# A change to a kernel

A Trainium2 kernel in raw Bass. Each change is traced through the code before it is run; then its result is given, and at the end why.

## The inputs

From the reference program:

~~~python
D_MODEL = 1024
BATCH = 1
SEQ = 1024
DEPTH = 1
GLA_HEADS = 4
GLA_DK = 64
GLA_DV = 128
GLA_RANK = 16
GLA_TAU = 16.0
GLA_CHUNK = 16
DIFF_HEADS = 4
DIFF_DH = 64
DIFF_DV = 2 * DIFF_DH
Q_BLOCK = 128
ALIBI_MAX_BIAS = 8.0
D_FF = 2816
EPS = 1e-6
N_BRANCH = 2
N_MOD = 9
GLA_KW = GLA_HEADS * GLA_DK
GLA_VW = GLA_HEADS * GLA_DV
DIFF_QW = DIFF_HEADS * 2 * DIFF_DH
DIFF_VW = DIFF_HEADS * DIFF_DV
IN_SIZES = (GLA_KW, GLA_KW, GLA_VW, GLA_VW, GLA_RANK, DIFF_QW, DIFF_QW, DIFF_VW, N_BRANCH * D_MODEL)
IN_COLS = GLA_KW * 2 + GLA_VW * 2 + GLA_RANK + DIFF_QW * 2 + DIFF_VW + N_BRANCH * D_MODEL
kernel_name = "hybrid_gla_diffattn_macaron_adaln"
_drawn_inputs = setup_inputs
def setup_inputs(seed: int = 0) -> dict:
    key = jax.random.key(seed)
    ks = jax.random.split(key, 24)
    L, D = DEPTH, D_MODEL
    nrm = jax.random.normal
    def gain(k, n):
        return 1.0 + 0.02 * nrm(k, (L, n), jnp.float32)
    return {
        "x": nrm(ks[0], (BATCH, SEQ, D), jnp.float32),
        "c": nrm(ks[1], (BATCH, D), jnp.float32),
        "w_ada": nrm(ks[2], (L, D, N_MOD * D), jnp.float32) * (0.5 * D ** -0.5),
        "b_ada": 0.02 * nrm(ks[3], (L, N_MOD * D), jnp.float32),
        "ffn1_norm": gain(ks[4], D),
        "ffn1_w_in": nrm(ks[5], (L, D, 2 * D_FF), jnp.float32) * D ** -0.5,
        "ffn1_w_out": nrm(ks[6], (L, D_FF, D), jnp.float32) * D_FF ** -0.5,
        "mix_norm": gain(ks[7], D),
        "w_in": nrm(ks[8], (L, D, IN_COLS), jnp.float32) * D ** -0.5,
        "gla_alpha_w2": nrm(ks[9], (L, GLA_RANK, GLA_KW), jnp.float32) * GLA_RANK ** -0.5,
        "gla_alpha_b": 0.1 * nrm(ks[10], (L, GLA_KW), jnp.float32),
        "gla_head_norm": gain(ks[11], GLA_DV),
        "diff_lq1": 0.1 * nrm(ks[12], (L, DIFF_DH), jnp.float32),
        "diff_lk1": 0.1 * nrm(ks[13], (L, DIFF_DH), jnp.float32),
        "diff_lq2": 0.1 * nrm(ks[14], (L, DIFF_DH), jnp.float32),
        "diff_lk2": 0.1 * nrm(ks[15], (L, DIFF_DH), jnp.float32),
        "diff_head_norm": gain(ks[16], DIFF_DV),
        "w_branch_a": nrm(ks[17], (L, GLA_VW, D), jnp.float32) * GLA_VW ** -0.5,
        "w_branch_b": nrm(ks[18], (L, DIFF_VW, D), jnp.float32) * DIFF_VW ** -0.5,
        "w_out": nrm(ks[19], (L, D, D), jnp.float32) * D ** -0.5,
        "ffn2_norm": gain(ks[20], D),
        "ffn2_w_in": nrm(ks[21], (L, D, 2 * D_FF), jnp.float32) * D ** -0.5,
        "ffn2_w_out": nrm(ks[22], (L, D_FF, D), jnp.float32) * D_FF ** -0.5,
        "final_norm": 1.0 + 0.02 * nrm(ks[23], (D,), jnp.float32),
    }
def setup_inputs(seed=0):
    import zlib
    import numpy as np
    out = dict(_drawn_inputs(seed))
    spreads = {}
    factors = {'b_ada': 2.951,
     'ffn1_norm': 8.0,
     'mix_norm': 8.0,
     'gla_alpha_b': 8.0,
     'gla_head_norm': 23.342,
     'diff_lq1': 7.387,
     'diff_lk1': 3.125,
     'diff_lq2': 64.0,
     'diff_lk2': 6.233,
     'diff_head_norm': 64.0,
     'ffn2_norm': 30.442,
     'final_norm': 8.42}
    for name, (base, spread) in spreads.items():
        noise = np.random.default_rng([zlib.crc32(name.encode()), seed]).standard_normal(out[name].shape)
        drawn = base * np.exp(spread * noise) if base else spread * noise
        out[name] = __import__('jax').numpy.asarray(drawn.astype(out[name].dtype))
    for name, factor in factors.items():
        out[name] = (out[name] * factor).astype(out[name].dtype)
    return out
~~~

## The kernel

This version passes the check below. Parts that the changes do not touch are left out, as marked.

~~~python
import numpy as np
import concourse.bass as bass
from concourse import mybir
from contextlib import ExitStack
import itertools
F32 = mybir.dt.float32
F32R = mybir.dt.float32r
I32 = mybir.dt.int32
ALU = mybir.AluOpType
ACT = mybir.ActivationFunctionType
AX = mybir.AxisListType
P = 128
D = 1024
S = 1024
KT = D // P
TT = S // P
HALF = S // 2
D_FF = 2816
FT = D_FF // P
PAIRS = FT // 2
# ... lines 21 to 24 left out
SLOTS = 3
HS_SLOTS = 2 * SLOTS
TILE_HS = 7 * (FT - CLASSIC)
DOWN_STEPS = 7 * PAIRS
FFN_HS = 8 + TILE_HS + DOWN_STEPS
GLA_H, GLA_DK, GLA_DV, GLA_RANK, GLA_TAU = 4, 64, 128, 16, 16.0
DIFF_H, DIFF_DH, DIFF_DV, ALIBI = 4, 64, 128, 8.0
# ... lines 32 to 42 left out
U_GA, U_GQ, U_GK, U_GV = 0, 1, 3, 5
U_HEAD, U_BRANCH = 9, 25
U_OUT = U_BRANCH + 12
MIX_UNITS = U_OUT + KT
EARLY = 3
_order = [("gate", 0, m) for m in range(EARLY)] + [("w", 0, 0), ("gate", 0, 3), ("w", 0, 1)]
_order += [("w", _br, _i) for _br in range(2) for _i in range(0 if _br else 2, 4)]
BRANCH_UNIT = {what: U_BRANCH + n for n, what in enumerate(_order)}
MB = 0
GATES = [(0, m) for m in range(EARLY + 1, KT)] + [(1, m) for m in range(KT)]
# ... lines 53 to 62 left out
READS = 4 * 7
# ... lines 64 to 70 left out
def build_program(nc, a, out):
    ctx = ExitStack()
    with ctx:
        def sb(name, shape, dt=F32):
            return ctx.enter_context(nc.sbuf_tensor(name, shape, dt))
        def sem(name):
            return ctx.enter_context(nc.semaphore(name))
        ident = sb("ident", [P, P])
        ones = sb("ones", [P, P])
# ... lines 80 to 83 left out
        gate_c = sb("gate_c", [P, 2, KT])
        dsh = sb("dsh", [P, 2, 4])
        c_act = sb("c_act", [P, KT])
        eps_c = sb("eps_c", [P, 1])
# ... lines 88 to 92 left out
        rs_col = sb("rs_col", [P, 4])
# ... lines 94 to 104 left out
        def at(st_, name, shape, dt=F32):
            return st_.enter_context(nc.sbuf_tensor(name, shape, dt))
        FRONT = 18 * 1024
# ... lines 108 to 138 left out
        with stage() as st_:
            at(st_, "pad_x", [P, 8 * 1024 // 4])
            x_op = at(st_, "x_op", [P, 3, 2, HALF], F32R)
# ... lines 142 to 149 left out
            s2_b = at(st_, "s2_b", [P, 4, HALF])
        with stage() as st_:
# ... lines 152 to 158 stand in the diff
            unm = at(st_, "unm", [P, 4, 4, HALF])
        with stage() as st_:
# ... lines 161 to 169 left out
        def sm(name, shape, dt=F32):
            return at(mixer_stage, name, shape, dt)
        far = sm("far", [P, 9 * S])
        rar = sm("rar", [P, 8 * S], F32R)
        u_hi = sm("u_hi", [P, 2, KT, HALF], F32R)
        u_lo = sm("u_lo", [P, 2, KT, HALF], F32R)
        ffn_sq = [bufs[:, j, :] for j in (2, 3)]
        mix_sq = [far[:, j * HALF:(j + 1) * HALF] for j in (0, 1)]
        sq_b = [ffn_sq, mix_sq, ffn_sq, ffn_sq]
# ... lines 179 to 185 stand in the diff
        def un_place(n, hf, k):
            return (unm if n == 1 else unf)[:, hf + 2 * (k // 4), k % 4, :]
# ... lines 188 to 226 left out
        ssq = sm("ssq", [P, 4])
# ... lines 228 to 230 left out
        mx = sm("mx", [P, 2, 2, 2])
        nmx = sm("nmx", [P, 2, 2])
        lsum = sm("lsum", [P, 2, 2])
        rec = sm("rec", [P, 2, 2])
# ... lines 235 to 248 stand in the diff
        ps = [ctx.enter_context(nc.psum_tensor(f"ps{i}", [P, HALF], F32)) for i in range(8)]
        def fm(name):
# ... lines 251 to 253 left out
        vec_t = sem("vec_t")
# ... lines 255 to 258 left out
        h_act = sem("h_act")
        ada_in = [sem(f"ada_in{j}") for j in range(KT)]
# ... lines 261 to 266 stand in the diff
        gate_low, GATE_LOW = root_ready, TT
        gate_used, GATE_USED = x_t, 4 * TT
# ... lines 269 to 277 left out
        hs_ready = sem("hs_ready")
        hs_used = sem("hs_used")
# ... lines 280 to 295 left out
        unit_done = sem("unit_done")
# ... lines 297 to 299 left out
        ln_ready = sem("ln_ready")
# ... lines 301 to 312 left out
        x_ready = sem("x_ready")
        sum_pool = sem("sum_pool")
        sum_dve = sem("sum_dve")
        acc_done = sem("acc_done")
        y_ready = sem("y_ready")
# ... lines 318 to 383 left out
        zz_ready = sem("zz_ready")
        zhi_ready = sem("zhi_ready")
# ... lines 386 to 398 left out
        y_t = sem("y_t")
        o_ready = sem("o_ready")
# ... lines 401 to 403 left out
        block = ctx.enter_context(nc.Block())
# ... lines 405 to 416 left out
        for hd in range(DIFF_H):
# ... lines 418 to 442 left out
        def unit_count(hd, i):
            if hd < DIFF_H - 1:
                return MB + r_unit(hd) + {1: 1, 6: 2, 7: 4}[i]
            return MB + r_unit(hd) + (i + 1) // 2
        FIRST = [("k", 0), ("k", 1), ("q", 0), ("q", 1)]
        def first_ready(engine, n):
            if n % 2 == 0:
                engine.wait_ge(first_done, n // 2 + 1)
            else:
                engine.wait_ge(unit_done, MB + U_HEAD + n // 2 + 1)
# ... lines 453 to 458 stand in the diff
                engine.wait_ge(h_dve, i // 2 + 1)
# ... lines 460 to 465 left out
        by_product = [(hf, 4 * kg + j) for hf, kg in ((1, 0), (0, 1), (0, 0), (1, 1)) for j in range(4)]
# ... lines 467 to 492 left out
        def half(hf):
            return slice(hf * HALF, (hf + 1) * HALF)
        def tile(t):
            return slice(t * P, (t + 1) * P)
# ... lines 497 to 503 left out
        def k_products(eng, t, c, levels):
            for l in levels:
                e = first_halves(ed[c][:, l * P:(l + 1) * P], l)
                mult = eng.tensor_tensor(e, e, first_halves(gk[c][:, tile(t)], l), ALU.mult)
# ... lines 508 to 518 left out
        def down_hs(f, n):
            return f * FFN_HS + 8 + TILE_HS + n
# ... lines 521 to 529 left out
        def hs_place(n):
            r = ring_of(n)
            return w_hi[:, r // 2, hs_cols(r)], w_lo[:, r // 2, hs_cols(r)]
        def wa_count(n):
            return n // FFN_HS * (TILE_HS + DOWN_STEPS) + n % FFN_HS - 8 + 1
        def down_bank(p):
            return 0 if p % 2 else 4
        def bank_of(t):
            return 0 if t % 2 else 4
        def raw_halves(t):
            gate, up = 2 * t % SLOTS, (2 * t + 1) % SLOTS
# ... lines 541 to 555 left out
        def weight_sum(engine, f, n, odd):
# ... lines 557 to 570 left out
            elif which == Q_S1:
                engine.tensor_tensor(q2, q2, q3, ALU.add).then_inc(done, 1)
# ... lines 573 to 580 left out
        def x_loaded(f, n):
            j = n % 4
            per = (DOWN_STEPS - j + 3) // 4
# ... lines 584 to 586 left out
        def pieces_in(f, t):
            if f == 1:
                return (96 + 4 * (t - CLASSIC), 100 + 4 * (t - CLASSIC)) if t < CLASSIC + 4 else (112, 112)
# ... lines 590 to 596 stand in the diff
            return slice(n % 2 * HALF, (n % 2 + 1) * HALF)
        def ffn_loads(slot):
            return (2 * FT - slot + SLOTS - 1) // SLOTS
        def raw_loads(f, r):
            return f * (ffn_loads(r % SLOTS) + MIX_LOADS) + r // SLOTS + 1
        def mix_loads(u):
            return ffn_loads(u % SLOTS) + u // SLOTS + 1 + (len(GATES) // SLOTS if u >= U_GV else 0)
        def gate_slot(j):
            return (U_GV + j) % SLOTS
        def gate_loads(j):
            slot = gate_slot(j)
# ... lines 608 to 671 left out
        def _(sp):
# ... lines 673 to 741 left out
            def ada_whole(m, k):
                slot = m * KT + k
# ... lines 744 to 791 left out
            W = a["w_in"][0]
            def mix_columns(u, w, c):
                columns(u, w, slice(c, c + P))
# ... lines 795 to 800 left out
            def gate_columns(j):
                br, m = GATES[j]
                gate_raw_free(sp, j)
                c = C_GATE + D * br + P * m
                sp.dma_start(w_raw[:, gate_slot(j), :].rearrange("p (k m) -> p k m", k=KT),
                             W[:, c:c + P].rearrange("(k p) m -> p k m", p=P)).then_inc(w_in_sem[gate_slot(j)], 16)
# ... lines 807 to 811 left out
            def gate_back(i):
# ... lines 813 to 820 stand in the diff
                    for j in range(SLOTS):
                        gate_columns(j)
                    for t in range(GATE_TILES):
                        if t > 0:
                            gates_out(t - 1)
                        for j in (2 * t + SLOTS, 2 * t + SLOTS + 1):
                            if j < len(GATES):
                                gate_columns(j)
                    mix_columns(U_GV, W, c)
                    mix_columns(U_GV + 1, W, starts[u + 1])
                    gates_out(GATE_TILES - 1)
# ... lines 832 to 839 stand in the diff
                    sp.dma_start(w2b[2 * GLA_RANK:2 * GLA_RANK + 1, :], a["gla_alpha_b"]).then_inc(w2_in, 16)
                    sp.dma_start(h_dram, h[:].rearrange("p k s -> p (k s)")).then_inc(spill, 16)
            for (what, br, i), u in BRANCH_UNIT.items():
                if what == "gate":
                    mix_columns(u, W, C_GATE + D * br + P * i)
                else:
                    wb = (a["w_branch_a"][0], a["w_branch_b"][0])[br]
                    n = MB + u
# ... lines 848 to 851 left out
                if (what, br, i) == ("w", 1, 1):
                    sp.wait_ge(unit_done, BRANCH_UNIT["gate", 0, EARLY] + 1)
                    sp.wait_ge(gate_out, GATE_OUT + 16 * len(GATES))
                    for j in range(4):
                        gate_back(j)
# ... lines 857 to 870 stand in the diff
            for t in range(TT):
                if t < 4:
                    sp.wait_ge(o_ready, 4 + t + 1)
                    sp.dma_start(out[0][t * P:(t + 1) * P, :], o_tile[t]).then_inc(o_stored, 16)
                    continue
                c = slice(0 if t < TT - 1 else HALF, D)
                sp.wait_ge(o_ready, 4 + t + 1)
                sp.wait_ge(o_dve, t - 3)
                sp.dma_start(out[0][t * P:(t + 1) * P, c], o_tile[t][:, c]).then_inc(o_stored, 16)
            sp.wait_ge(o_stored, 16 * (TT + 1))
        @block.gpsimd
        def _(pool):
            nc.gpsimd.memset(ident[:], 0.0).then_inc(const_ready, 1)
            nc.gpsimd.memset(ones[:], 1.0).then_inc(const_ready, 1)
            nc.gpsimd.memset(eps_c[:], EPS).then_inc(const_ready, 1)
# ... lines 886 to 916 left out
            def split_unit(u):
                slot = u % SLOTS
                pool.wait_ge(w_in_sem[slot], 16 * mix_loads(u))
                slot_free(pool, u)
                nc.gpsimd.tensor_scalar(w_hi[:, slot, :], w_raw[:, slot, :], 1.0, 0.0,
                                        ALU.mult, ALU.add).then_inc(w_high, 1)
                unit_low(u)
# ... lines 924 to 945 left out
            def adds(n, first=0, last=2 * KT):
                for hf, k in SQUARES[n][first:last]:
                    if k == 0:
                        continue
                    pool.wait_ge(sq_ready, sq_count(n, hf, k))
                    c = add_count(n, hf, k)
                    if k >= 2:
                        pool.wait_ge(sq_used, c - 1)
                    nc.gpsimd.tensor_tensor(rstd[n][hf], rstd[n][hf], sq_b[n][c % 2], ALU.add).then_inc(sq_used, 1)
# ... lines 955 to 962 left out
            def norm(n):
# ... lines 964 to 970 left out
                elif n == 1:
# ... lines 972 to 977 left out
                    split_unit(U_GQ + 1)
                    lows(n, 0, (7,))
# ... lines 980 to 986 stand in the diff
                    lows(n, 0, (1,))
# ... lines 988 to 1089 left out
            for t in range(TT):
                if t % 4 == 0:
                    pool.wait_ge(rstd_ready, t // 4 + 1)
                nc.gpsimd.tensor_scalar(root_diag[:, t, :], ident[:], x_rs[:, t:t + 1], None,
                                        ALU.mult).then_inc(root_ready, 1)
# ... lines 1095 to 1100 stand in the diff
            for t in range(TT):
                if t == 0:
# ... lines 1103 to 1111 left out
            nc.gpsimd.tensor_scalar(bias_b, bias_b, -DIFF_DH ** 0.5 * 2.0 ** (-ALIBI / DIFF_H), 0.0, ALU.mult,
                                    ALU.add).then_inc(bias_ready, 1)
# ... lines 1114 to 1120 left out
        def _(act):
# ... lines 1122 to 1126 left out
            def squares(n, first, last):
                for hf, k in SQUARES[n][first:last]:
                    h_final(n, hf, k)
                    out_ = rstd[n][hf]
                    if (hf, k) in added(n):
                        c = add_count(n, hf, k)
                        if c > 2:
                            act.wait_ge(sq_used, c - 2)
                        out_ = sq_b[n][c % 2]
                    nc.scalar.activation(out_, h[:, k, half(hf)], ACT.Square).then_inc(sq_ready, 1)
            def root(n, hf):
                act.wait_ge(ms_done, 2 * n + hf - 1)
                nc.scalar.activation(root_place(n, hf), ms_bank(n, hf)[:], ACT.Ln, bias=eps_c[:, 0:1],
                                     scale=1.0 / D).then_inc(ln_ready, 1)
                act.wait_ge(ln_ready, 2 * n + hf + 1)
                nc.scalar.activation(root_place(n, hf), root_place(n, hf), ACT.Exp,
                                     scale=-0.5).then_inc(rstd_ready, 1)
# ... lines 1144 to 1365 left out
            def mixer():
# ... lines 1367 to 1410 left out
                def gla_rms(t):
                    n = piece_at["ms", t]
                    act.wait_ge(piece_ready, n + 1)
                    nc.scalar.activation(og_rs, ps[4 + n % 2][:], ACT.Ln, bias=eps_c[:, 0:1],
                                         scale=1.0 / GLA_DV).then_inc(piece_used, 1)
# ... lines 1416 to 1475 left out
                def rms_b(hd, hf):
                    n = 2 * hd + hf
                    act.wait_ge(obsq_ready, 4 * n + 4)
                    nc.scalar.activation(ssq[:], ssq[:], ACT.Ln, bias=eps_c[:, 0:1],
                                         scale=1.0 / DIFF_DV).then_inc(bln_ready, 1)
# ... lines 1481 to 1551 left out
                def high_z(ks):
                    for k in ks:
                        for hf in range(2):
                            act.wait_ge(zz_ready, 2 * KT + 2 * k + hf + 1)
# ... lines 1556 to 1562 stand in the diff
                        high_z(range(KT))
                        break
                    for m in range(EARLY + 1):
                        early = br == 0 and m < EARLY
                        if not early:
                            act.wait_ge(unit_done, MB + BRANCH_UNIT["gate", br, m] + 1)
                        for hf in range(2):
                            n = 2 * KT * br + 2 * m + hf
# ... lines 1571 to 1577 left out
                            else:
                                act.wait_ge(zz_ready, n - 1)
# ... lines 1580 to 1586 left out
            def x_copy(i):
                t, kg = x_group(i)
# ... lines 1589 to 1593 left out
            def x_root(hf):
                tokens = slice(4 * hf, 4 * hf + 4)
                act.wait_ge(sq_ready, 8 * hf + 8)
                nc.scalar.activation(x_rs[:, tokens], x_ss[:, tokens], ACT.Ln, bias=eps_c[:, 0:1],
                                     scale=1.0 / D).then_inc(ln_ready, 1)
                act.wait_ge(ln_ready, hf + 1)
                nc.scalar.activation(x_rs[:, tokens], x_rs[:, tokens], ACT.Exp, scale=-0.5).then_inc(rstd_ready, 1)
            def first_norm():
                act.wait_ge(scale_ready, 1)
                act.wait_ge(h_act, 4 * TT - 4)
                for hf, k in by_half:
                    j = piece(0, hf, k)
                    un = un_place(0, hf, k)
                    if k % 2:
                        nc.scalar.activation(un, un, ACT.Identity, bias=mod[:, k:k + 1],
                                             scale=scale_c[:, 0, k:k + 1]).then_inc(un2_ready, 1)
# ... lines 1610 to 1639 left out
            classic_high(1, 0)
            norm(2)
# ... lines 1642 to 1653 stand in the diff
            for j in range(4):
                act.wait_ge(y_t, 8 + j + 1)
                nc.scalar.activation(o_tile[4 + j][:, half(0)], ps[j][:], ACT.Copy,
                                     scale=rs_col[:, j:j + 1]).then_inc(o_ready, 1)
            act.wait_ge(o_ready, 12)
            act.dma_start(out[0][(TT - 1) * P:S, half(0)], o_tile[TT - 1][:, half(0)]).then_inc(o_stored, 16)
        @block.vector
        def _(dve):
            def chunk(m):
                acc = acc_of(m)
                for k in range(KT):
                    piece_ = ada_full[:, KT * m + k, :]
                    dve.wait_ge(ada_in[m * KT // 2 + k // 2], 32)
                    if k == 0:
                        nc.vector.tensor_scalar(acc, piece_, c_act[:, 0:1], None, ALU.mult).then_inc(ada_used, 1)
                    else:
                        dve.wait_ge(ada_used, KT * m + k)
                        nc.vector.scalar_tensor_tensor(acc, piece_, c_act[:, k:k + 1], acc,
                                                       ALU.mult, ALU.add).then_inc(ada_used, 1)
# ... lines 1673 to 1690 left out
            def scale(n, g):
# ... lines 1692 to 1757 left out
            def adds(n, first, last):
                for hf, k in added(n)[first:last]:
                    c = add_count(n, hf, k)
                    dve.wait_ge(sq_ready, sq_count(n, hf, k))
                    if c > 1:
                        dve.wait_ge(sq_used, c - 1)
                    nc.vector.tensor_tensor(rstd[n][hf], rstd[n][hf], sq_b[n][c % 2], ALU.add).then_inc(sq_used, 1)
# ... lines 1765 to 1840 left out
            def fast_tile(f, t):
# ... lines 1842 to 1871 left out
                dve.wait_ge(hs_used, n + 6)
                nc.vector.tensor_tensor(g0_b, u3_b, ps[b + 3][:], ALU.add).then_inc(tile_step, 1)
                some_pieces(2)
                dve.wait_ge(silu_ready, 2 * (f * FT + t) + 2)
                if t % 2 == 0:
                    dve.wait_ge(hid_out, 16 * (f * DOWN_STEPS + 7 * (t // 2)))
                nc.vector.tensor_tensor(prod_place(t, 0), g0_b, ps[b][:], ALU.mult).then_inc(tile_step, 1)
                dve.wait_ge(hs_used, n + 7)
                nc.vector.tensor_tensor(u2_b, u2_b, ps[b + 2][:], ALU.add).then_inc(tile_step, 1)
                dve.wait_ge(tile_step, step(f, t, C01))
                nc.vector.tensor_tensor(prod_place(t, 1), g1_b, u2_b, ALU.mult).then_inc(tile_step, 1)
                hidden_sums(t, tile_step, step(f, t, PROD1), f if t == LAST else None)
            def reads(f, p):
                mu, hf = ((0, 1), (0, 1), (0, 0), (1, 0), (1, 0), (0, 0), (1, 1))[p]
                dve.wait_ge(hs_used, down_hs(f, (p + 1) * PAIRS))
                dve.wait_ge(acc_done, READS * f + 4 * p)
                for j in range(4):
# ... lines 1889 to 1894 stand in the diff
                    if n > 3:
                        x_low(f, n)
                    if k == 1 and p > 0:
                        reads(f, p - 1)
                    for j, at_step in enumerate(ADD_AT):
                        if at_step == n:
                            adds(2 * f + 1, j, j + 1)
# ... lines 1902 to 1906 left out
                    if f == 1 and 44 <= n < 48:
                        dve.wait_ge(sq_ready, sq_count(3, 1, n - 44))
                        nc.vector.tensor_scalar(h[:, n - 44, half(1)], h[:, n - 44, half(1)], final_gain(n - 44), None,
                                                ALU.mult).then_inc(y_ready, 1)
                    if f == 1 and 60 <= n < 64:
                        nc.vector.tensor_scalar(gain_diag[:, n - 60, :], ident[:], final_gain(4 + n - 60), None,
                                                ALU.mult).then_inc(diag_ready, 1)
# ... lines 1914 to 1952 left out
            def mixer():
# ... lines 1954 to 1992 left out
                def scores(t, c):
# ... lines 1994 to 2001 left out
                    for l in range(LEVELS):
                        for hh in range(2):
                            cols = slice(l * P // 2, (l + 1) * P // 2)
                            dve.wait_ge(chain, n + 2 * l + hh + 1)
                            last = nc.vector.copy_predicated(second_halves(st[:, tile(2 * c + hh)], l),
# ... lines 2007 to 2134 left out
                def low_y(br, j):
                    dve.wait_ge(yhi_ready, 4 * br + j + 1)
                    low_part(y_lo[br][j], (ya if br == 0 else yb)[:, j, :], y_hi[br][j], ylo_ready)
# ... lines 2138 to 2184 left out
                def low_z(ks):
                    for k in ks:
                        for hf in range(2):
# ... lines 2188 to 2197 stand in the diff
                            dve.wait_ge(pa_done, 4 * br + m // 2 + 1)
                        else:
                            dve.wait_ge(unit_done, MB + BRANCH_UNIT["w", br, m // 2] + 1)
                        for hf in range(2):
                            n = 2 * KT * br + 2 * m + hf
                            if (br, m) in GATES:
                                i = GATES.index((br, m))
                                gate_here(dve, i)
                                sig = staged[i][:, half(hf)]
# ... lines 2207 to 2210 left out
                            if br == 0:
                                nc.vector.tensor_tensor(z[m][:, half(hf)], sig, product,
                                                        ALU.mult).then_inc(zz_ready, 1)
                            else:
                                nc.vector.tensor_tensor(sig_b[hf], sig, product, ALU.mult).then_inc(gz_ready, 1)
# ... lines 2216 to 2223 left out
            def x_copy(i):
                t, kg = x_group(i)
# ... lines 2226 to 2240 left out
            for j in range(2):
                nc.vector.tensor_tensor_reduce(out=lamj[:], in0=lamv[0:1, 2 * j, :], in1=lamv[0:1, 2 * j + 1, :],
                                               scale=1.0, scalar=0.0, op0=ALU.mult, op1=ALU.add,
# ... lines 2244 to 2250 left out
            nc.vector.tensor_scalar(lams[:, 5:6], lams[:, 4:5], -LAM_INIT, None, ALU.add).then_inc(lam_ready, 1)
# ... lines 2252 to 2254 left out
            scale(0, "ffn1_norm")
            first_norm()
            ffn(0)
            second_norm()
# ... lines 2259 to 2270 stand in the diff
            def three(out_, w, x, start, stop):
                for q, (i, j) in enumerate(((0, 0), (0, 1), (1, 0))):
                    mm = nc.tensor.matmul(out_, w[i], x[j], start=(start and q == 0), stop=(stop and q == 2))
                return mm
            def mean_square(n, hf):
                pe.wait_ge(sq_used, half_added(n, hf))
                nc.tensor.matmul(ms_bank(n, hf)[:], ones[:], rstd[n][hf], start=True, stop=True).then_inc(ms_done, 1)
# ... lines 2278 to 2281 left out
            def first_units():
                for hf, k in by_half:
# ... lines 2284 to 2294 left out
                    if (hf, k) == (1, KT - 1):
                        mm.then_inc(unit_done, 2)
                    if (hf, k) == (0, 6):
                        mean_square(1, 1)
                    if (hf, k) == (0, KT - 1):
                        pe.wait_ge(w_split, U_GQ + 2)
                        pe.wait_ge(acc_done, READS)
# ... lines 2302 to 2305 left out
                mm.then_inc(unit_done, 1)
            def column_sums(m):
# ... lines 2308 to 2310 left out
                    pe.wait_ge(half_used, 2 * KT * (m - 1))
                acc = acc_of(m)
# ... lines 2313 to 2319 stand in the diff
                        pe.wait_ge(made, first + 2 * k + 2)
                    c = slice(k * P, (k + 1) * P)
                    for w, u in ((w_hi, u_hi), (w_hi, u_lo), (w_lo, u_hi)):
                        for hf in range(2):
# ... lines 2324 to 2329 stand in the diff
                for hf in ((0, 1), (1, 0))[t]:
                    order = [(k, i) for i in range(2) for k in range(KT)]
                    if (t, hf) == (0, 0) or (f, t) == (1, 0):
                        order = [(k, i) for k in range(KT) for i in range(2)]
                    for k, i in order:
                        unit = 2 * t + i
                        pe.wait_ge(hs_ready, (2 if k < 4 else 4) if (f, t) == (0, 0) else f * FFN_HS + 2 * unit + 2)
# ... lines 2337 to 2343 left out
                        if k == KT - 1:
                            if hf == (1, 0)[t]:
                                mm.then_inc(hs_used, 2)
# ... lines 2347 to 2361 left out
            def gate_product(n, block, bank, first):
                pe.wait_ge(gate_low, GATE_LOW + n + 1)
                w_h, w_l = gate_place(n)
# ... lines 2365 to 2400 left out
            def fast_tile(f, t):
# ... lines 2402 to 2426 left out
                pe.wait_ge(tile_step, step(f, t, U3))
# ... lines 2428 to 2436 stand in the diff
                    elif n == PAIRS:
                        pe.wait_ge(tile_step, step(f, LAST, PROD1))
                    elif k == 0:
                        pe.wait_ge(acc_done, READS * f + 4 * (p - 1))
                    pe.wait_ge(hs_ready, down_hs(f, n) + 1)
                    pe.wait_ge(x_ready, f * DOWN_STEPS + n + 1)
                    w_h, w_l = hs_place(down_hs(f, n))
                    for m in range(4):
                        for q, (w, x) in enumerate(((w_h, 0), (w_h, 1), (w_l, 0))):
# ... lines 2446 to 2448 left out
                    mm.then_inc(hs_used, 1)
# ... lines 2450 to 2457 left out
            def mixer():
                first_units()
                pe.wait_ge(low_ready, 2)
                project(U_GK, U_GK % SLOTS, 4).then_inc(unit_done, 1)
                project(U_GK + 1, (U_GK + 1) % SLOTS, 0).then_inc(unit_done, 1)
                for t in range(GATE_TILES):
                    gate_tile(t)
                def turn_v(src, bank, gate):
                    for t in range(TT):
                        mm = nc.tensor.transpose(ps[bank + t // 4][:, tile(t % 4)], src[:, tile(t)], ident[:])
                        if gate and t % 4 == 3:
                            mm.then_inc(v_tr, 1)
                    if not gate:
                        mm.then_inc(v_tr, 1)
# ... lines 2472 to 2478 stand in the diff
                        mm.then_inc(z_done, 1)
                def values_unit(hd):
# ... lines 2481 to 2483 left out
                        pe.wait_ge(gate_step, gate_step_at(GATE_TILES - 1, G_C01))
# ... lines 2485 to 2491 stand in the diff
                        values_unit(hd + 1)
# ... lines 2493 to 2566 left out
                for t in range(TT):
                    for c in range(CT):
                        scores(t, c)
                        if t < TT - 1:
                            after = {1 if t % 2 == 0 and c == 0 else 0: (0,), 2: (1,)}
# ... lines 2572 to 2754 left out
                for hf in range(2):
                    for m in range(LATE, KT):
                        slot = (U_OUT + m) % SLOTS
# ... lines 2758 to 2767 left out
            for i in range(4 * TT):
                t, kg = x_group(i)
# ... lines 2770 to 2772 left out
                if i == 2 * TT:
                    pe.wait_ge(lam_s, 2)
                    nc.tensor.matmul(ps[6][:, 0:2], ones[0:1, :], lams[0:1, 0:2], start=True, stop=True).then_inc(lam_ps, 1)
# ... lines 2776 to 2781 left out
                for k in range(4):
                    out_, block = ps[X_BANK[i % 4]][:, tile(k)], x_tile[t][:, tile(4 * kg + k)]
                    if i < 2 * TT:
                        mm = nc.tensor.transpose(out_, block, ident[:])
                    else:
                        mm = nc.tensor.matmul(out_, block, root_diag[:, t, :], start=True, stop=True)
# ... lines 2788 to 2791 left out
                    column_sums(1)
            pe.wait_ge(h_act, 4 * TT - 4)
# ... lines 2794 to 2821 stand in the diff
         "gla_alpha_w2", "gla_alpha_b", "gla_head_norm", "diff_lq1", "diff_lk1", "diff_lq2", "diff_lk2",
         "diff_head_norm", "w_branch_a", "w_branch_b", "w_out", "ffn2_norm", "ffn2_w_in", "ffn2_w_out",
# ... lines 2824 to 2837 left out
~~~

## The check

Each version is built for the chip and then run in the instruction-level simulator with its race detector on. The run must end, and the outputs must be finite and agree with the reference within bounds. A version can fail by a data race, a semaphore race, a deadlock, NaN or inf, wrong values, a read of memory that it has not written, or a refusal by the build. The simulator fills memory that was never written with NaN and refuses most reads of bytes that still belong to an earlier tile.

## Change 1, to the kernel above

~~~diff
--- before.py
+++ after.py
@@ -152,7 +152,7 @@
             at(st_, "pad_diag", [P, 64 * 1024 // 4])
             gain_diag = at(st_, "gain_diag", [P, 4, P])
         with stage() as st_:
-            at(st_, "pad_out", [P, FRONT // 4])
+            at(st_, "pad_out", [P, 68 * 1024 // 4])
             o_tile = [at(st_, f"o_tile{j}", [P, D])[:] for j in range(8)]
         with stage() as st_:
             at(st_, "pad_unm", [P, 28 * 1024 // 4])
@@ -179,7 +179,9 @@
         ffn_rstd = [bufs[:, j, :] for j in (0, 1)]
         mix_rstd = [far[:, j * HALF:(j + 1) * HALF] for j in (2, 3)]
         rstd = [ffn_rstd, mix_rstd, ffn_rstd, ffn_rstd]
-        keep = sm("keep", [P, 4, HALF])
+        with ExitStack() as st_:
+            keep = at(st_, "keep", [P, 4, HALF])
+        keep_f = sm("keep_f", [P, 4, HALF], F32R)
         ga_w = sm("ga_w", [P, KT, 2 * GLA_RANK], F32R)
         def half_(hf):
             return slice(hf * HALF, (hf + 1) * HALF)
@@ -235,14 +237,16 @@
         ratio = sm("ratio", [P, 2])
         def y_places(places):
             return [y_parts[:, j - 8, :] if j >= 8 else rar[:, j * S:(j + 1) * S] for j in places]
-        y_hi = [y_places((0, 6, 8, 11)), y_places((0, 6, 1, 4))]
-        y_lo = [y_places((2, 7, 9, 10)), y_places((2, 7, 3, 5))]
+        keep_r = keep_f[:].rearrange("p a b -> p (a b)")
+        y_b = [u_hi[:, j, KT - 2:KT, :].rearrange("p a b -> p (a b)") for j in range(2)]
+        y_hi = [y_places((0, 6, 8, 11)), [y_b[0], keep_r[:, 0:S]] + y_places((1, 4))]
+        y_lo = [y_places((2, 7, 9, 10)), [y_b[1], keep_r[:, S:2 * S]] + y_places((3, 5))]
         z = [far[:, j * S:(j + 1) * S] for j in (6, 7, 5, 8, 0, 1, 2, 3)]
         sig_b = [far[:, 4 * S + j * HALF:4 * S + (j + 1) * HALF] for j in range(2)]
         gu2_b, gu3_b, gg0_b, gg1_b, go0_b, go1_b, gs_raw = [h[:, 4 + j // 2, half_(j % 2)] for j in range(7)]
         G_ROW, O_ROW = h[:, 5, :], h[:, 6, :]
         staged = [u_lo[:, j // 4, 2 * (j % 4):2 * (j % 4) + 2, :].rearrange("p a b -> p (a b)").bitcast(F32) for j in range(8)]
-        staged += [staged[0], staged[1]] + [keep[:, 2 * j:2 * j + 2, :].rearrange("p a b -> p (a b)") for j in range(2)]
+        staged += [staged[j] for j in (0, 1, 7, 3)]
         gate_dram = nc.dram_tensor("gate_dram", (len(GATES), P, S), F32).ap()
         h_dram = nc.dram_tensor("h_dram", (P, KT * S), F32).ap()
         hid_dram = nc.dram_tensor("hid_dram", (7, PAIRS, P, HALF), F32).ap()
@@ -261,6 +265,7 @@
         ada_used = sem("ada_used")
         quarter_in, QUARTER_BASE = ada_in[:7], (32, 32, 32, 32, 32, 32, 32)
         quarter_rest = [sem(f"quarter_rest{j}") for j in range(2)]
+        block_done, BLOCK_BASE = vec_t, 1
         h_dve = sem("h_dve")
         gate_high, GATE_HIGH = h_dve, 4
         root_ready = sem("root_ready")
@@ -453,6 +458,7 @@
         def q_scale(hd):
             return 4.0 ** hd
         X_BANK = (0, 1, 4, 5)
+        GAIN_BANK = (5, 6, 7, 4)
         Z_BANK = (2, 3, 6, 7)
         def x_copied(engine, i):
             if i < TT and i % 2:
@@ -590,7 +596,7 @@
             if t < CLASSIC + 4:
                 return ((0, 2), (2, 7), (7, 12), (12, 16))[t - CLASSIC]
             group, r = divmod(t - 3, 3)
-            return (16 * group + 5 * r, 16 * group + (5, 10, 16)[r]) if group < 6 else (96, 96)
+            return (16 * group + 6 * r, 16 * group + (6, 12, 16)[r]) if group < 6 else (96, 96)
         def summed_in(f, t):
             return {6: 8}.get(t) if f == 1 else {6: 2, 9: 3, 12: 4, 15: 5, 18: 6, 21: 7}.get(t)
         def hs_cols(n):
@@ -813,8 +819,9 @@
                 s_, base = gate_in[i % 4]
                 if i >= 4:
                     sp.wait_ge(s_, base + 16 * (i // 4))
-                if i in (8, 9):
-                    sp.wait_ge(zz_ready, 2 * GATES[i - 8][1] + 2)
+                if i >= 8:
+                    br, m = GATES[(0, 1, 7, 3)[i - 8]]
+                    sp.wait_ge(zz_ready, 2 * KT * br + 2 * m + 2)
                 sp.dma_start(staged[i], gate_dram[i]).then_inc(s_, 16)
             for u, c in enumerate(starts):
                 if u == U_GV:
@@ -832,8 +839,10 @@
                     continue
                 if u == U_GV + 1:
                     continue
-                mix_columns(u, W, c)
+                if u != U_GK:
+                    mix_columns(u, W, c)
                 if u == SLOTS - 1:
+                    mix_columns(U_GK, W, starts[U_GK])
                     sp.wait_ge(acc_done, READS)
                     for j in range(2):
                         sp.dma_start(w2b[j * GLA_RANK:(j + 1) * GLA_RANK, :], a["gla_alpha_w2"][0]).then_inc(w2_in, 16)
@@ -857,14 +866,15 @@
                 if (what, br, i) == ("w", 1, 2):
                     for j in range(4, 8):
                         gate_back(j)
-            for j in (8, 10, 11):
-                if j == 10:
-                    mix_columns(U_OUT, a["w_out"][0], 0)
-                    gate_back(9)
-                gate_back(j)
+            gate_back(8)
+            gate_back(9)
+            mix_columns(U_OUT, a["w_out"][0], 0)
+            gate_back(11)
+            sp.wait_ge(unit_done, BRANCH_UNIT["w", 0, 3] + 1)
             sp.wait_ge(yhi_ready, 8)
             sp.wait_ge(ylo_ready, 8)
             sp.dma_start(h[:].rearrange("p k s -> p (k s)"), h_dram).then_inc(h_back, 16)
+            gate_back(10)
             for m in range(1, KT):
                 mix_columns(U_OUT + m, a["w_out"][0], m * P)
             ffn(1)
@@ -980,7 +990,6 @@
                     pool.wait_ge(mod_ready, N_MOD - 1)
                     pool.wait_ge(x_ready, DOWN_STEPS)
                     nc.gpsimd.memset(low, 1.0).then_inc(low_init, 1)
-                    split_unit(U_GK)
                 else:
                     adds(n, 0, 14)
                     classic_low(1, 0)
@@ -1095,6 +1104,7 @@
             norm(0)
             ffn(0)
             norm(1)
+            split_unit(U_GK)
             split_unit(U_GK + 1)
             gates()
             straight(U_GV, U_HEAD + SLOTS - U_GV)
@@ -1556,7 +1566,7 @@
                             copy(u_hi[:, hf, k, :], z[k][:, half(hf)], zhi_ready)
                 for br in range(2):
                     if br == 1:
-                        act.wait_ge(unit_done, MB + BRANCH_UNIT["w", 0, 3] + 1)
+                        act.wait_ge(unit_done, MB + BRANCH_UNIT["gate", 0, EARLY] + 1)
                         act.wait_ge(yb_ready, 2 * DIFF_H)
                         for j in range(4):
                             high_y(1, j)
@@ -1642,12 +1652,12 @@
             ffn(1)
             for i in range(8):
                 kg, t = i // 4, i % 4
-                if i in (2, 3):
-                    squares(3, 8 + 2 * i, 10 + 2 * i)
+                if i in (2, 4):
+                    squares(3, 10 + i, 12 + i)
                 act.wait_ge(y_t, i + 1)
                 nc.scalar.activation(o_tile[t][:, half(kg)], ps[i][:], ACT.Copy).then_inc(o_ready, 1)
             act.wait_ge(ms_done, 6)
-            nc.scalar.activation(rs_col[:], ps[7][:, 0:4], ACT.Ln, bias=eps_c[:, 0:1], scale=1.0 / D).then_inc(ln_ready, 1)
+            nc.scalar.activation(rs_col[:], ps[4][:, 0:4], ACT.Ln, bias=eps_c[:, 0:1], scale=1.0 / D).then_inc(ln_ready, 1)
             act.wait_ge(ln_ready, 8)
             nc.scalar.activation(rs_col[:], rs_col[:], ACT.Exp, scale=-0.5).then_inc(rstd_ready, 1)
             act.wait_ge(rstd_ready, 8)
@@ -1889,6 +1899,14 @@
                     m = 4 * mu + j
                     nc.vector.scalar_tensor_tensor(h[:, m, half(hf)], ps[down_bank(p) + j][:], gate_c[:, f, m:m + 1],
                                                    h[:, m, half(hf)], ALU.mult, ALU.add).then_inc(acc_done, 1)
+            def last_read(j):
+                if j < 3:
+                    dve.wait_ge(block_done, BLOCK_BASE + j + 1)
+                else:
+                    dve.wait_ge(hs_used, down_hs(1, DOWN_STEPS))
+                dve.wait_ge(acc_done, 2 * READS - 4)
+                nc.vector.scalar_tensor_tensor(h[:, 4 + j, half(1)], ps[down_bank(6) + j][:], gate_c[:, 1, 4 + j:5 + j],
+                                               h[:, 4 + j, half(1)], ALU.mult, ALU.add).then_inc(acc_done, 1)
             def down(f):
                 for n in range(DOWN_STEPS):
                     p, k = divmod(n, PAIRS)
@@ -2188,10 +2206,9 @@
                             dve.wait_ge(zhi_ready, 2 * k + hf + 1)
                             low_part(u_lo[:, hf, k, :], z[k][:, half(hf)], u_hi[:, hf, k, :], zlo_ready)
                 for br in range(2):
-                    if br == 1:
-                        for j in range(4):
-                            low_y(1, j)
                     for m in range(KT):
+                        if br == 0 and m >= 4:
+                            low_y(1, m - 4)
                         if (br, m) == (1, 6):
                             low_z(range(6))
                         if m % 2 == 0:
@@ -2259,12 +2276,15 @@
             mixer()
             norm(2)
             ffn(1)
-            reads(1, 6)
-            adds(3, 10, 14)
+            for j in range(4):
+                last_read(j)
+                if j > 0:
+                    adds(3, 9 + j, 10 + j)
+            adds(3, 13, 14)
             dve.wait_ge(rstd_ready, 8)
             for j in range(4):
                 dve.wait_ge(y_t, 12 + j + 1)
-                nc.vector.tensor_scalar(o_tile[4 + j][:, half(1)], ps[4 + j][:], rs_col[:, j:j + 1], None,
+                nc.vector.tensor_scalar(o_tile[4 + j][:, half(1)], ps[GAIN_BANK[j]][:], rs_col[:, j:j + 1], None,
                                         ALU.mult).then_inc(o_dve, 1)
         @block.tensor
         def _(pe):
@@ -2313,7 +2333,7 @@
                 for j in range(KT):
                     mm = nc.tensor.matmul(sum_cols(m)[:, j:j + 1], acc[:, tile(j)], ones[:, 0:1], start=True, stop=True)
                 mm.then_inc(ada_sum, 1)
-            def project(n, slot, bank, first=None, made=None):
+            def project(n, slot, bank, first=None, made=None, after=None):
                 pe.wait_ge(w_split, n + 1)
                 for k in range(KT):
                     if first is not None:
@@ -2324,6 +2344,9 @@
                             mm = nc.tensor.matmul(ps[bank + hf][:], w[:, slot, c], u[:, hf, k, :],
                                                   start=(k == 0 and u is u_hi and w is w_hi),
                                                   stop=(k == KT - 1 and w is w_lo))
+                    if after is not None and k < KT - 1:
+                        for t in ((0, 1) if k == 0 else (k + 1,)):
+                            after(t)
                 return mm
             def classic(f, t):
                 n = 2 * f
@@ -2428,9 +2451,53 @@
                 product(n + 5, T4, b + 3, True)
                 pe.wait_ge(tile_step, step(f, t, C11))
                 product(n + 6, B11, b + 2, False)
+            def last_steps():
+                def block(m, steps):
+                    for n in steps:
+                        if m == 0:
+                            pe.wait_ge(hs_ready, down_hs(1, n) + 1)
+                            pe.wait_ge(x_ready, DOWN_STEPS + n + 1)
+                        w_h, w_l = hs_place(down_hs(1, n))
+                        for q, (w, x) in enumerate(((w_h, 0), (w_h, 1), (w_l, 0))):
+                            mm = nc.tensor.matmul(ps[down_bank(6) + m][:], w[:, tile(m)], x_op[:, n % 3, x, :],
+                                                  start=False, stop=(n == DOWN_STEPS - 1 and q == 2),
+                                                  skip_group_check=True)
+                        if m == 3:
+                            mm.then_inc(hs_used, 1)
+                        elif n == DOWN_STEPS - 1:
+                            mm.then_inc(block_done, 1)
+                first, last = (DOWN_STEPS - 3, DOWN_STEPS - 2), (DOWN_STEPS - 1,)
+                block(0, first)
+                block(1, first)
+                turn_y(0)
+                turn_y(1)
+                block(0, last)
+                block(2, first)
+                block(1, last)
+                turn_y(2)
+                turn_y(3)
+                block(3, first)
+                block(2, last)
+                block(3, last)
+            def turn_y(i):
+                kg, t = i // 4 % 2, 4 * (i // 8) + i % 4
+                if i % 4 == 0:
+                    pe.wait_ge(y_ready, (8, 12, 4)[i // 4])
+                if i // 4 == 0:
+                    pe.wait_ge(acc_done, 2 * READS - 4)
+                if i // 4 == 1:
+                    pe.wait_ge(acc_done, 2 * READS - 4 + i - 3)
+                if i >= 8:
+                    pe.wait_ge(o_ready, i - 7)
+                for k in range(4 * kg, 4 * kg + 4):
+                    mm = nc.tensor.transpose(ps[i % 8][:, tile(k - 4 * kg)], h[:, k, tile(t)], ident[:])
+                mm.then_inc(y_t, 1)
             def down(f):
                 for n in range(DOWN_STEPS):
                     p, k = divmod(n, PAIRS)
+                    if f == 1 and n == DOWN_STEPS - 3:
+                        last_steps()
+                        break
                     if n == 0:
                         pe.wait_ge(tile_step, step(f, LAST - 1, PROD1))
                         pe.wait_ge(mod_ready, 8 + f)
@@ -2472,7 +2539,7 @@
                 pe.wait_ge(w2_in, 48)
                 pe.wait_ge(gate_sig, GATE_SIG + 4 * (GATE_TILES - 2) + 2)
                 pe.wait_ge(gate_step, gate_step_at(GATE_TILES - 2, G_C01))
-                for t in range(TT):
+                def decay_of(t):
                     mm = nc.tensor.matmul(ps[Z_BANK[t // 2]][:, (t % 2) * KW:(t % 2 + 1) * KW], low[:, tile(t)], w2b[:],
                                           start=True, stop=True)
                     if t % 2:
@@ -2485,7 +2552,7 @@
                     else:
                         pe.wait_ge(vt_act, hd - 1)
                         pe.wait_ge(vt_dve, hd - 1)
-                    project(u, u % SLOTS, 4 * (hd % 2)).then_inc(unit_done, 1)
+                    project(u, u % SLOTS, 4 * (hd % 2), after=decay_of if hd == 0 else None).then_inc(unit_done, 1)
                 values_unit(0)
                 for hd in range(GLA_H):
                     if hd + 1 < GLA_H:
@@ -2794,28 +2861,23 @@
             ffn(0)
             mixer()
             ffn(1)
-            for i in range(12):
-                kg, t = i // 4 % 2, 4 * (i // 8) + i % 4
-                if i % 4 == 0:
-                    pe.wait_ge(y_ready, (8, 12, 4)[i // 4])
-                if i == 4:
-                    pe.wait_ge(acc_done, 2 * READS)
-                if i >= 8:
-                    pe.wait_ge(o_ready, i - 7)
-                for k in range(4 * kg, 4 * kg + 4):
-                    mm = nc.tensor.transpose(ps[i % 8][:, tile(k - 4 * kg)], h[:, k, tile(t)], ident[:])
-                mm.then_inc(y_t, 1)
-            pe.wait_ge(o_ready, 8)
+            for i in range(4, 10):
+                turn_y(i)
+            pe.wait_ge(o_ready, 5)
             pe.wait_ge(sq_used, half_added(3, 1))
             for j in range(4):
-                mm = nc.tensor.matmul(ps[7][:, j:j + 1], rstd[3][1][:, tile(j)], ones[:, 0:1], start=True, stop=True)
+                mm = nc.tensor.matmul(ps[4][:, j:j + 1], rstd[3][1][:, tile(j)], ones[:, 0:1], start=True, stop=True)
             mm.then_inc(ms_done, 1)
+            turn_y(10)
+            turn_y(11)
             pe.wait_ge(diag_ready, 4)
             for j in range(4):
                 if j == 3:
                     pe.wait_ge(ln_ready, 8)
+                else:
+                    pe.wait_ge(o_ready, 6 + j)
                 for k in range(4):
-                    mm = nc.tensor.matmul(ps[4 + j][:, tile(k)], h[:, 4 + k, tile(4 + j)], gain_diag[:, k, :], start=True,
+                    mm = nc.tensor.matmul(ps[GAIN_BANK[j]][:, tile(k)], h[:, 4 + k, tile(4 + j)], gain_diag[:, k, :], start=True,
                                           stop=True)
                 mm.then_inc(y_t, 1)
 NAMES = ["x", "c", "w_ada", "b_ada", "ffn1_norm", "ffn1_w_in", "ffn1_w_out", "mix_norm", "w_in",
~~~

### Trace

1. Hunks in order.
- `pad_out` 18 KiB → 68 KiB: the eight 4 KiB `o_tile` rows move to stage offsets 68–100 KiB.
- `keep` gets a scoped allocation, followed by `keep_f`, the same shape in F32R.
- `y_hi[1]`, `y_lo[1]` use `u_hi[:, 0/1, 6:8]`, `keep_r`, and `rar` places 1, 4, 3, 5. `staged[8..11]` = staged 0, 1, 7, 3.
- `block_done` aliases `vec_t`, base 1. `GAIN_BANK` is (5, 6, 7, 4).
- `pieces_in` cuts at 6, 12, 16.
- SP: new `gate_back` waits, `U_GK` load earlier, order 8, 9, 11, h reload, 10.
- Pool: `split_unit(U_GK)` after `norm(1)`.
- ACT: earlier `high_y(1, j)`, squares at i = 2 and 4, Ln from `ps[4]`.
- DVE: `last_read`, `low_y(1, ·)` in branch 0, adds interleaved.
- PE: `project(after=)`, `decay_of`, `last_steps`, `turn_y`, new tail.

2. Buffers of branch b. Could `high_y(1, j)` overwrite u_hi k = 6, 7 while a projection reads it? `_order` gives gate 0, 1, 2, w(0,0), gate 3. Printed gate units in `BRANCH_UNIT` end at (0,3); the others are in `GATES`. ACT waits `unit_done >= BRANCH_UNIT["gate", 0, EARLY] + 1`, EARLY = 3, MB = 0, so the last projection from u_hi is complete. DVE's `low_y` waits `yhi_ready >= 4 + j + 1`, which inherits that. Closed.

3. The reverse: `high_z` writes u_hi k = 6 after `zz_ready >= 16 + 12 + hf + 1`. That value needs z[6] of branch 1, which DVE makes only after `unit_done` of w(1,3). All reads of y_b by PE precede it. For k < 6 the columns are disjoint from y_b.

4. rar places 1, 4, 3, 5 are not among branch a's (0, 6, 2, 7), and the shared 0, 6, 2 and 7 are dropped, so the removed wait for w(0,3) has no victim there. `keep_r` replaces staged 10 and 11 there, which also move away. The early readers of `keep` are on left-out lines. `keep_f` follows a released block of the same 8 KiB, so the space does not grow.

5. Staged gates. GATES: indices 0–3 = (0,4..7), 4–11 = (1,0..7). i = 8 waits zz 10 for (0,4); i = 9 waits 12 for (0,5); i = 11 waits 16 for (0,7); i = 10 waits 16 + 6 + 2 = 24 for (1,3), whose gate was staged 7. All match the evicted reader. The semaphores gate_in[i % 4] are 0, 1, 3, 2, each waited to base + 32 before its third load, so the swapped order is harmless. `low_z(range(6))` at (1,6) writes u_lo k 0–5; staged 10 is hf 1, k 6–7 and staged 11 is hf 0, k 6–7. Neither is touched; staged 8 and 9 are used at m = 4, 5 before it.

6. Does the SP order cycle? `gate_back(8)` needs DVE at (0,4), which first does `low_y(1, 0)`, needing ACT's `high_y(1, 0)`. ACT needs gate unit 3 and `yb_ready`. No SP action after gate 8 is in that chain. `gate_back(10)` needs zz 24, from w(1,0) and w(1,1), loaded earlier in the loop. The h reload between needs `yhi_ready` 8, `ylo_ready` 8 and w(0,3), all upstream. The new w(0,3) wait replaces what the old high_y wait implied, so y_parts readers stay covered.

7. `U_GK` load: u = 2 loads unit 2 then unit 3, u = 3 skips, so once each. The Pool split moves later but before `U_GK + 1`, so `w_split` order stays 3, 4.

8. `pieces_in`: 0–6, 6–12, 12–16 is contiguous. The old r = 2 already had 6 pieces, so a tile can take 6.

9. `decay_of`: k = 0 emits t = 0, 1; k = 1..6 emit 2..7, eight in all. Banks 2, 3, 6, 7 against project's 0, 1, so no zero region of the open groups is cleared (the Trainium skill's PSUM page makes that region the bank and quadrants written). The decay products now also wait for the last gate tile and for `w_split` of unit 5. Could their consumers hold either back? Those lines are left out; no printed line shows it.

10. `last_steps`: DOWN_STEPS = 77, steps 74, 75, 76 with x_op slots 2, 0, 1, all distinct. Block 0 waits `hs_ready` and `x_ready` for each step; blocks 1–3 follow on the same queue. Loading step 76's x needs only step 73's use, so delaying `hs_used` for 74 until block 3 makes no cycle. Banks 4–7 were started at step 0, so `start=False` accumulates. Block 3 increments hs_used three times, restoring the count.

11. `last_read(0..2)` wait `block_done` 2, 3, 4; PE increments once per block 0, 1, 2 at step 76. `last_read(3)` waits the full `hs_used`. Bank 4 is then read while PE writes 6 or 5; no bank is shared.

12. `turn_y(0..3)` write banks 0–3 after `acc_done` 52, so p = 5 is read out. They also wait `y_ready` 8. Does that need `mean_square(3, 0)` skipped by the `break`? The call and the rest of the `y_ready` increments are on left-out lines; the ACT tail has no root for it, so it lies inside ffn(1). If it stood at step 74 or later PE would hang; nothing printed places it there.

13. ACT/DVE/PE cycle: squares 12, 13 at i = 2 need acc_done 53, 54, which need blocks 0 and 1; PE's turns 2, 3 need nothing from ACT. DVE adds 10, 11, 12 pair with squares 12, 13, 14. Squares 14 and 15 come after copy 3 and need adds 10 and 11. That chain advances.

14. Tail: turn 4..7 wait acc_done 53..56, one per bank read. Turn 8, 9 wait o_ready 1, 2. The sums go to bank 4 after o_ready 5. Gains go to banks 5, 6, 7 after o_ready 6, 7, 8, and to bank 4 after `ln_ready` 8, the Ln that reads it. DVE reads the same `GAIN_BANK[j]` after y_t 13..16. ACT reads `ps[0..3]` after y_t 9..12. Counts agree.

15. `o_tile` is now written while PE still reads x_op at 8–20 KiB; the move off 18 KiB avoids it. gain_diag ends at 66 KiB, below 68. What ffn(1) holds at 68–100 KiB is on left-out lines. The 100 KiB extent is below mixer_stage's 132 KiB of far, rar, u_hi and u_lo alone.

16. No printed line fails. The riskiest new access is the early branch-b write into u_hi, closed by the gate-3 `unit_done` wait; residual doubt sits with the half-0 mean square and the new o_tile range. The forecast is a pass.

Verdict before the run: it passes the check (chance of passing: 75 in 100).

### Result

The version failed with a data race.

~~~text
RaceCondition: Single-core race (core 0)
WRITE(u_hi) without proper synchronization with prior op READ(u_hi) which is PE instruction #6505, but this WRITE is only synchronized with PE instructions through #6502.
Prior Instruction I-18946 :  PE Matmult out=[dt.float32@ps0_set:[[512, 128], [1, 512]]] in=[dt.float32r@u_hi_set+3072:[[8192, 128], [1, 512]], dt.float32r@w_lo_set+128:[[3072, 128], [1, 128]]] start_tensor_calc=False stop_tensor_calc=False tile_size=(128, 128) tile_position=(0, 0) 
Current Instruction I-5801 : ACT Activation wait:S[zz_ready]>=29 out=[dt.float32r@u_hi_set+3072:[[8192, 128], [1, 512]]] in=[dt.float32@far_set+2048:[[9216, 128], [1, 512]], 0, 1, 0] func=ActivationFunctionType.Copy  update:S[zhi_ready]++1
~~~

## Trying a fix

The pending ACT write waits `zz_ready` 29 = 16 + 2·6 + 0 + 1, so it is `high_z` at k = 6, hf = 0, writing `u_hi` from 6·512 = 3072. PE matmul #6505 reads those bytes as `y_b[0]`, with `w_lo` slot 0; the wait covers PE only through #6502. Unit w(1,3) is 36, slot 0. Step 3 claims that z[6] needs its `unit_done`. For even m, DVE waits only `pa_done`, here 8; `unit_done` guards odd m. So z[6] can be ready while the unit's m = 7 products, likely including #6505, still read branch b. The change set this off by placing `y_hi[1][0]` and `y_lo[1][0]` in `u_hi`. Before k = 6, ACT needs w(1,3)'s `unit_done`; its queue order then covers k = 7 and both halves. Waiting there leaves k < 6 and DVE's m = 6 work unchanged.

~~~diff
--- before.py
+++ after.py
@@ -1562,4 +1562,6 @@
                 def high_z(ks):
                     for k in ks:
+                        if k == KT - 2:
+                            act.wait_ge(unit_done, MB + BRANCH_UNIT["w", 1, 3] + 1)
                         for hf in range(2):
                             act.wait_ge(zz_ready, 2 * KT + 2 * k + hf + 1)
~~~

The wait counts 37 units, the value DVE already uses for m = 7, so every read of both `y_b` places ends before they are overwritten. DVE's `low_z(range(6))` needs only k < 6, and m = 7 needs no z[6] split in the printed lines, so no cycle appears. No space or semaphore count changes. The unreached tail remains the larger risk: `last_steps`, its left-out half-0 mean square and the early `o_tile` writes. A pass is likelier than not. Chance of passing: 77 in 100.

The patched version passed the check.

The run confirms that ordering `high_z` after w(1,3)'s `unit_done` cures the reported race, and the tail the forecast doubted also passes in the simulator; the patched version was not run on a chip. The move of y into `u_hi` stays. Given up is the overlap of converting z[6] with the unit's m = 7 products. The wait covers the whole unit and may end later than the last `y_b` read. PE's lines for this unit, with its increments of `pa_done` and `unit_done`, are left out; that `pa_done` comes before the m = 7 products rests on the message, which orders the write after #6502 but not after #6505, and on the patched run. No other printed place needs the same mending.

## Why change 1 failed

The rule comes from the code and the run: an overwrite must be ordered after the operand's last reader, and a signal given halfway through a unit does not do that when the second half reads the operand again. Before the change these operands lay in `rar`, apart from `high_z`'s target.

A chip is exposed as well: the Trainium skill's architecture page says engines run independently, ordered only by semaphores. No chip run shows it.

The trace in hindsight. Step 3 went wrong. It picked the right pair, `high_z` against PE's reads of `y_b`, and the right value, then closed it with "which DVE makes only after `unit_done` of w(1,3)". The wait was not evaluated at m = 6, where the printed `if m % 2 == 0:` selects the other semaphore. The sentence "All reads of y_b by PE precede it" therefore had nothing behind it.

Step 16 repeated the gap: it named the early write of y into `u_hi` as the riskiest access, whereas the fault is the later write of z over y. Step 12 left its `mean_square` question open; the patched version keeps those lines and ends its run, so no hang arose there in the simulator.

To carry over. When an operand moves into a buffer that a later stage overwrites, evaluate the writer's wait at the exact index that first touches the shared block. Check whether it comes after the last read of that block or, as `pa_done` does for even m, only after half of a unit whose other half reads the block again.
